# A change to a kernel

A Trainium2 kernel in Tile for eight cores. Each change is traced through the code before it is run; then its result is given, and at the end why.

## The inputs

From the reference program:

~~~python
D_MODEL = 1024
BATCH = 1
SEQ = 256
DEPTH = 1
DEC_BATCH = 1
DEC_SEQ = 2048
PAST_LEN = 128
GRID_W = 64
WIN_ROWS = 8
WIN_COLS = 16
NA_HEADS = 8
NA_HEAD_DIM = D_MODEL // 16
NA_WIDTH = NA_HEADS * NA_HEAD_DIM
F_GROUPS = 8
F_GROUP_DIM = D_MODEL // 16
F_WIDTH = F_GROUPS * F_GROUP_DIM
MIX_WIDTH = NA_WIDTH + F_WIDTH
IN_WIDTH = 4 * NA_WIDTH + 2 * F_WIDTH
Q_BLOCK_COLS = 16
N_COL_BLOCKS = GRID_W // Q_BLOCK_COLS
K_SLAB_COLS = 2 * Q_BLOCK_COLS
RMS_EPS = 1e-6
NEG_INF = -1e30
kernel_name = 'hybrid_na_fourier_encoder'
_drawn_inputs = setup_float32
def setup_float32(seed: int = 0) -> dict:
    key = jax.random.key(0)
    ks = jax.random.split(key, 12)
    f32 = jnp.float32
    nrm = lambda k, shp: jax.random.normal(k, shp, f32)
    return {
        'x_prompt': nrm(ks[0], (BATCH, SEQ, D_MODEL)),
        'x_sample': nrm(ks[1], (DEC_BATCH, DEC_SEQ, D_MODEL)),
        'w_in': nrm(ks[2], (DEPTH, D_MODEL, IN_WIDTH)) * D_MODEL ** -0.5,
        'rpb': nrm(ks[3], (DEPTH, NA_HEADS, 2 * WIN_ROWS - 1, 2 * WIN_COLS - 1)) * 0.5,
        'w_fourier': nrm(ks[4], (DEPTH, F_WIDTH, F_WIDTH)) * F_WIDTH ** -0.5,
        'b_fourier': nrm(ks[5], (DEPTH, F_WIDTH)) * 0.01,
        'g_pre': 1.0 + 0.1 * nrm(ks[6], (DEPTH, D_MODEL)),
        'g_na': 1.0 + 0.1 * nrm(ks[7], (DEPTH, NA_WIDTH)),
        'g_f': 1.0 + 0.1 * nrm(ks[8], (DEPTH, F_WIDTH)),
        'w_out': nrm(ks[9], (DEPTH, MIX_WIDTH, D_MODEL)) * MIX_WIDTH ** -0.5,
        'g_post': 1.0 + 0.1 * nrm(ks[10], (DEPTH, D_MODEL)),
    }
def setup_float32(seed=0):
    import zlib
    import numpy as np
    out = dict(_drawn_inputs(seed))
    spreads = {}
    factors = {'b_fourier': 7.811}
    for name, (base, spread) in spreads.items():
        noise = np.random.default_rng([zlib.crc32(name.encode()), seed]).standard_normal(out[name].shape)
        drawn = base * np.exp(spread * noise) if base else spread * noise
        out[name] = __import__('jax').numpy.asarray(drawn.astype(out[name].dtype))
    for name, factor in factors.items():
        out[name] = (out[name] * factor).astype(out[name].dtype)
    return out
def setup_inputs():
    return {k: jnp.asarray(v).astype(jnp.bfloat16) for k, v in setup_float32(0).items()}
~~~

## The kernel

This version passes the check below. Parts that the changes do not touch are left out, as marked.

~~~python
import contextlib
import numpy as np
import ml_dtypes
from concourse import mybir
import concourse.bass as bass
from concourse.libnrt import get_dma_mask_from_physical, logical_to_physical_core_id
BF = mybir.dt.bfloat16
F32 = mybir.dt.float32
ALU = mybir.AluOpType
ACTF = mybir.ActivationFunctionType
EPS = 1e-6
BIG = 1e30
NWARM = 14
SW, SWP = 64, 128
NPA, NPP = 23 * SW, 7 * SWP
def input_shard_spec():
    c = ("core_a", "core_b", "hbm")
    return {
        "x_prompt": (None, c, None),
        "x_sample": (None, c, None),
        "rpb": (None, c, None, None),
    }
def phys_of(arm, r):
    lg = arm.logical - arm.logical % 8 + r
    return logical_to_physical_core_id(lg, 0, trn_type="TRN2")
def bf(a):
    return np.ascontiguousarray(a).astype(ml_dtypes.bfloat16)
def make_consts():
    c = np.arange(64)
    ang = 2 * np.pi * np.outer(c, c) / 64
    C, S = np.cos(ang), np.sin(ang)
# ... lines 32 to 50 left out
    n1p = np.arange(128)[:, None]
    n1s = (s_ // 16 * 16 + s_ % 4 * 4 + s_ // 4 % 4)[:, None]
    G = np.zeros((128, 18, 2, 128))
    for n2 in range(18):
# ... lines 55 to 98 left out
    r = np.arange(128)
    mm = np.concatenate([r[:, None] % w == r[None, :] % w for w in (32, 64)], 1).astype(np.float32)
    return bf(np.eye(128)), bf(small), bf(G.reshape(128, 18 * 2 * 128)), mm, bf(ka.reshape(64, -1)), bf(qa.reshape(64, -1))
def kernel(tc, ins, outs):
# ... lines 103 to 111 left out
    NS = small_np.shape[1]
# ... lines 113 to 115 left out
    padd = nc.dram_tensor("padd", [16 * (NPA + 1)], BF)
    paddP = nc.dram_tensor("paddP", [64 * (NPP + 1)], BF)
    ET = mybir.EngineType
    BQ, BK, BV, BZA, BU, BZF = 0, 512, 1024, 1536, 2048, 2560
    V, S, P, T = nc.vector, nc.scalar, nc.gpsimd, nc.tensor
    with contextlib.ExitStack() as st:
        pool = st.enter_context(tc.sbuf_pool(name="sb", bufs=1))
        wpool = st.enter_context(tc.sbuf_pool(name="wp", bufs=1))
        rot = st.enter_context(tc.sbuf_pool(name="rot", bufs=2))
        rot3 = st.enter_context(tc.sbuf_pool(name="rot3", bufs=3))
        pj_pool = st.enter_context(tc.psum_pool(name="pj", bufs=3))
        qk_pool = st.enter_context(tc.psum_pool(name="qk", bufs=2))
        py_pool = st.enter_context(tc.psum_pool(name="py", bufs=3))
        pj = lambda: pj_pool.tile([128, 512], F32, name="pj")
        py = lambda: py_pool.tile([128, 512], F32, name="py")
        nbank = [0]
        def bank():
            nbank[0] += 1
            return (pj, qk)[nbank[0] // 2 % 2]()
        qk = lambda: qk_pool.tile([128, 512], F32, name="qk")
        st.enter_context(tc.manual_schedule(engines={ET.PE, ET.Activation, ET.DVE, ET.Pool, ET.SP}))
        def sbt(shape, dt, name):
            return pool.tile(shape, dt, name=name)
# ... lines 139 to 144 left out
        vt = sbt([16, 128], BF, "vt")
        gna = sbt([128, 4], BF, "gna")
        wuk, wqv = (wpool.tile([128, 16, 512], BF, name=n) for n in ("wuk", "wqv"))
        W = {BU: wuk[:, 0:8], BK: wuk[:, 8:16], BQ: wqv[:, 0:8], BV: wqv[:, 8:16]}
        W.update({b_: wpool.tile([128, 8, 512], BF, name=f"w{b_}")[:] for b_ in (BZA, BZF)})
        Gs = wpool.tile([128, 18, 2, 128], BF, name="Gs")
# ... lines 151 to 155 left out
        xrP = sbt([128, 256], BF, "xrP")
        mm_ = sbt([128, 256], F32, "mm_")
        chC, chP, W2, W2l = small[:, 0:64], small[:, 64:320], small[:, 320:384], small[:, 384:448]
        ones = small[:, 448:449]
        hT = sbt([128, 8, 288], BF, "hT")
        src = {t: sbt([128, 4, 288], BF, "s_" + t) for t in "kqv"}
        su, sup = sbt([128, 4, 256], BF, "su"), sbt([128, 4, 32], BF, "sup")
# ... lines 163 to 165 left out
        us = wpool.tile([128, 8, 256], BF, name="us")
        up = sbt([128, 8, 32], BF, "up")
        zs = sbt([128, 8, 288], BF, "zs")
        vecs = sbt([128, 16], F32, "vecs")
        halfg = sbt([128, 8], F32, "halfg")
        nhalf = sbt([128, 1], F32, "nhalf")
        yT = sbt([64, 4, 8, 64], BF, "yT")
# ... lines 173 to 186 left out
        xsc = wpool.tile([128, 3, 1024], BF, name="xsc")
# ... lines 188 to 191 left out
        nc.sync.dma_start(out=idt[:], in_=id_d[:])
        hold = [None]
        def load(out, in_):
            d = nc.sync.dma_start(out=out, in_=in_)
            if hold[0] is not None:
                tc.add_manual_dep(d.ins, hold[0].ins.name, mybir.DependencyInfo(mybir.DependencyClass.Sync, mybir.DependencyReason.DATA), reason="let the exchange go first")
                hold[0] = None
            return d
        def load_w(base, k0=0, k1=8):
            load(W[base][:, k0:k1], w_in.rearrange("(k p) n -> p k n", p=128)[:, k0:k1, base:base + 512])
        load_w(BU, 0, 4)
        nc.sync.dma_start(out=vt[0:8], in_=ins["g_pre"][0].rearrange("(k p) -> k p", p=128))
        nc.sync.dma_start(out=vt[8:12], in_=ins["b_fourier"][0].rearrange("(k p) -> k p", p=128))
        nc.sync.dma_start(out=vt[12:16], in_=ins["g_f"][0].rearrange("(k p) -> k p", p=128))
        load_w(BU, 4, 8)
        load_w(BK)
        nc.sync.dma_start(out=rp[:], in_=ins["rpb"][0].rearrange("a b c -> a (b c)").to_broadcast([64, 465]))
        load_w(BQ)
        nc.sync.dma_start(out=gna[:], in_=ins["g_na"][0].rearrange("(q j) -> q j", j=4))
        V.memset(warm[:], 0.0)
        actw = sbt([128, 1], F32, "actw")
        S.activation(out=actw[:], in_=warm[:, 0:1], func=ACTF.Exp)
        V.memset(nhalf[:], -0.5)
        P.memset(pad[:], 0.0)
        wps = py()
        for i in range(NWARM):
            T.matmul(wps[:], lhsT=warm[:, 0:128], rhs=warm[:], start=True, stop=True)
        def rsqrt(out, ss, n, Pn=128):
            t = rot3.tile([128, 1], F32, name="rs_t")
            V.tensor_scalar(out=t[:Pn], in0=ss, scalar1=1.0 / n, scalar2=EPS, op0=ALU.mult, op1=ALU.add)
            P.tensor_tensor(out=out, in0=t[:Pn], in1=nhalf[:Pn], op=ALU.pow)
        xt = [(xn[:, 0], 128), (xn[:, 1], 128), (xpn[:], 32)]
        ssh = sbt([128, 4], F32, "ssh")
        def rms(i):
            xa, Pn = xt[i]
            S.activation(out=xsc[:Pn, i, 0:512], in_=xa[:, 0:512], func=ACTF.Square, scale=1.0 / 32, accum_out=ssx[:Pn, i:i + 1])
            V.tensor_tensor_reduce(out=xsc[:Pn, i, 512:1024], in0=xa[:, 512:1024], in1=xa[:, 512:1024], scale=1.0 / 1024, scalar=EPS, op0=ALU.mult, op1=ALU.add, accum_out=ssh[:Pn, i:i + 1])
            P.tensor_tensor(out=ssx[:Pn, i:i + 1], in0=ssx[:Pn, i:i + 1], in1=ssh[:Pn, i:i + 1], op=ALU.add)
            P.tensor_tensor(out=inv[:Pn, i:i + 1], in0=ssx[:Pn, i:i + 1], in1=nhalf[:Pn], op=ALU.pow)
        for i in (2, 0, 1):
            rms(i)
        pv = qk()[:].bitcast(BF)
        phs = [pj()[:].bitcast(BF) for _ in range(3)]
        def xscale(i):
            xa, Pn = xt[i]
            V.tensor_scalar(out=xsc[:Pn, i], in0=xa, scalar1=inv[:Pn, i:i + 1], scalar2=None, op0=ALU.mult)
            for k in range(8):
                ph = phs[k // 3]
                o = (k % 3) * 288 + 128 * i
                T.transpose(ph[:, o:o + Pn], xsc[:Pn, i, k * 128:(k + 1) * 128], ident[:Pn, :Pn])
# ... lines 242 to 244 left out
        xscale(1)
        V.tensor_copy(out=vecs[:], in_=pv[:, 0:16])
        for k in range(8):
            pin = phs[k // 3][:, (k % 3) * 288:(k % 3 + 1) * 288]
            if k % 5 in (1, 3):
                S.activation(out=hT[:, k], in_=pin, func=ACTF.Copy, scale=vecs[:, k:k + 1])
            else:
                V.tensor_scalar(out=hT[:, k], in0=pin, scalar1=vecs[:, k:k + 1], scalar2=None, op0=ALU.mult)
        rpv = rp[:].rearrange("p (a b) -> p a b", b=31)
        V.tensor_scalar(out=pad[:, 0:NPA].rearrange("p (a b) -> p a b", b=SW)[:, 4:19, 16:47], in0=rpv, scalar1=-1.0, scalar2=None, op0=ALU.mult)
        V.tensor_scalar(out=pad[:, NPA:].rearrange("p (a b) -> p a b", b=SWP)[:, :, 48:79], in0=rpv[:, 4:11], scalar1=-1.0, scalar2=None, op0=ALU.mult)
        def loads_bias():
            load(padd[:].rearrange("(q n) -> q n", q=16)[:, 0:NPA], pad[0:16, 0:NPA])
            load(paddP[:].rearrange("(q n) -> q n", q=64)[:, 0:NPP], pad[:, NPA:])
            load(small[:], small_d[:])
            load_w(BV)
        def loads_raw():
            rawf = raw[:].rearrange("p a b -> p (a b)")[:, 0:15 * SW + 48]
            for R2 in range(2):
                load(rawf[64 * R2:64 * R2 + 64], bass.AP(padd, (7 - 4 * R2) * SW + 15, [[NPA, 16], [-SW, 4], [1, 15 * SW + 48]]))
            rawPf = rawP[:].rearrange("p a b -> p (a b)")[:, 0:5 * SWP + 64]
            for rr in range(2):
                load(rawPf[64 * rr:64 * rr + 64], bass.AP(paddP, (1 - rr) * SWP + 63, [[NPP, 64], [1, 5 * SWP + 64]]))
        def loads_G():
            load(Gs[:].rearrange("p a b c -> p (a b c)"), G_d[:])
        def loads_aug():
            load(kd[64:128].rearrange("p a b -> p (a b)"), ka_d[:])
            load(q2[64:128].rearrange("p a b -> p (a b)"), qa_d[:])
        def loads_zw():
            load_w(BZF)
            load_w(BZA)
            wfv = ins["w_fourier"][0].rearrange("(R c) n -> R c n", R=8)
            load(wf[:, 0], wfv[:, 2:33:2])
            load(wf[:, 1], wfv[:, 62:30:-2])
            load(wf[:, 2], wfv[:, 1:32:2])
            load(wf[:, 3], wfv[:, 63:32:-2])
            load(wf[15:128:16, 1], wfv[:, 0])
        def loads_out():
            load(wo[:, 4:8], wov[512:1024].rearrange("(k p) n -> p k n", p=128))
            load(wo[:, 0:4], wov[0:512].rearrange("(q j) n -> q j n", j=4))
            load(mm_[:], mm_d[:])
            for n in range(2):
                load(gpost[64 * n:64 * n + 64], ins["g_post"][:, 512 * n:512 * n + 512].to_broadcast([64, 512]))
                for r in range(4):
                    load(xr[64 * n + 16 * r:64 * n + 16 * r + 16], xs.rearrange("(r j c) d -> r c j d", r=4, j=4)[r, :, :, 512 * n:512 * n + 512])
            for g in range(4):
                load(gpostP[32 * g:32 * g + 32], ins["g_post"][:, 256 * g:256 * g + 256].to_broadcast([32, 256]))
                load(xrP[32 * g:32 * g + 32], xp[:, 256 * g:256 * g + 256])
        ev_n = [0]
        def evac(out, in_, scale=None):
            ev_n[0] += 1
            if ev_n[0] % 2:
                if scale is None:
                    V.tensor_copy(out=out, in_=in_)
                else:
                    V.tensor_scalar(out=out, in0=in_, scalar1=scale, scalar2=None, op0=ALU.mult)
            else:
                S.activation(out=out, in_=in_, func=ACTF.Copy, scale=1.0 if scale is None else scale)
        def reuse(name, shape=(128, 8, 512)):
            t = wpool.tile(list(shape), BF, name=name)
            return t[:].rearrange("p a b -> p (a b)")
        shared = [kd[:], qd[:], vd[:], us[:], up[:], fx[:], fxP[:]]
        with tc.collective(replica_groups=G8, shared_outs=shared, sems=7) as cc:
            def send(n, out, in_, pat, **kw):
                inc = cc.remote_dma_broadcast_einops(out, in_, remote_sem=cc.sems[n], rearrange=pat, **kw)
                hold[0] = cc.last_trigger
                cc.wait_inc(cc.sems[n], inc, acquire=[out])
            PAT = "R (S p) j f -> S (j p) R f"
            def proj(t, base, k_outer=False):
                if k_outer:
                    ps = [qk(), qk(), py(), py()]
                    for k in range(8):
                        for j in range(4):
                            T.matmul(ps[j][:, 0:288], lhsT=W[base][:, k, j:512:4], rhs=hT[:, k], start=(k == 0), stop=(k == 7))
                    for j in range(4):
                        evac(su[:, j].rearrange("p (a r b) -> p a b r", a=4, r=4), ps[j][:, 0:256].rearrange("p (a b r) -> p a b r", a=4, r=4))
                    for j in range(4):
                        evac(sup[:, j], ps[j][:, 256:288])
                else:
                    for j in range(4):
                        p = bank()
                        for k in range(8):
                            T.matmul(p[:, 0:288], lhsT=W[base][:, k, j:512:4], rhs=hT[:, k], start=(k == 0), stop=(k == 7))
                        evac(src[t][:, j], p[:, 0:288], -0.125 if t == "q" else None)
            loads_bias()
            loads_raw()
            loads_G()
            loads_aug()
            proj("u", BU, True)
            send(0, us[0:64], su[:], PAT, sizes={"S": 8})
            send(1, up[0:64], sup[:], PAT, sizes={"S": 8})
            P.memset(vd[64:128], 0.0)
            proj("k", BK)
            send(2, kd[0:64], src["k"][:], PAT, sizes={"S": 8})
            proj("q", BQ)
            send(3, qd[0:64], src["q"][:], PAT, sizes={"S": 8})
            P.tensor_copy(out=raw2[:].rearrange("p a t r -> p a r t"), in_=raw[:].rearrange("p (a r) t -> p a r t", r=4)[:, :, :, 0:48])
            proj("v", BV)
            hold[0] = None
            send(4, vd[0:64], src["v"][:], PAT, sizes={"S": 8})
            loads_zw()
            loads_out()
            P.tensor_copy(out=q2[0:64, 16:18].rearrange("p a (s f) -> p (a s) f", f=32), in_=qd[0:64, :, 256:288])
            for j in range(4):
                P.tensor_copy(out=q2[0:64, 4 * j:4 * j + 4].rearrange("p i (s f) -> p (i s) f", f=64), in_=qd[0:64, :, 64 * j:64 * j + 64])
            abyy = reuse("wuk", (128, 16, 512))
            AB = abyy[:, 0:1024].rearrange("p (a b) -> p a b", b=64)
            ABP = sbt([128, 2, 256], BF, "ABP")
            yy = abyy[:, 4096:8192]
            Yt = yy[:, 0:2048].rearrange("p (i n r c) -> p i n r c", i=16, n=16, r=2)
            YT = yy[:, 2048:4096].rearrange("p (a b) -> p a b", b=128)
            usf = us[:].rearrange("p a b -> p (a b)")
            upf = up[:].rearrange("p a b -> p (a b)")
            for g in range(2):
                p = bank()
                for e in range(8):
                    n2 = 8 * g + e
                    T.matmul(p[:, 64 * e:64 * e + 64], lhsT=usf[0:64, n2:2048:16], rhs=chC[0:64], start=True, stop=True)
                evac(AB[:, 8 * g:8 * g + 8], p[:].rearrange("p (a b) -> p a b", a=8))
            p = bank()
            for e in range(2):
                T.matmul(p[:, 256 * e:256 * e + 256], lhsT=upf[0:64, e:256:2], rhs=chP[0:64], start=True, stop=True)
            evac(ABP[:], p[:].rearrange("p (a b) -> p a b", a=2))
            for g in range(4):
                p = bank()
                for e in range(4):
                    n2 = 4 * g + e
                    o = p[:, 128 * e:128 * e + 128]
                    T.matmul(o[:, 0:64], lhsT=Gs[:, n2, 0], rhs=AB[:, n2], start=True, stop=True)
                    T.matmul(o[:, 64:128], lhsT=Gs[:, n2, 1], rhs=AB[:, n2], start=True, stop=True)
                pin = p[:].rearrange("p (n i c) -> p n i c", n=8, i=16)
                o = Yt[:, :, 4 * g:4 * g + 4].rearrange("p i n r c -> p (n r) i c")
                evac(o, pin)
            p = bank()
            o = p[0:64, 0:256]
            A0, B0, mB0 = ABP[:, 0, 0:64], ABP[:, 0, 64:128], ABP[:, 0, 128:192]
            A1, B1, mB1, mA1 = (ABP[:, 1, 64 * i:64 * i + 64] for i in range(4))
            for e, (la, lb) in enumerate(((A1, mB1), (mA1, B1))):
                for i, (l, g_) in enumerate(((A0, Gs[:, 16, 0]), (mB0, Gs[:, 16, 1]), (la, Gs[:, 17, 0]), (lb, Gs[:, 17, 1]))):
                    T.matmul(o[:, 128 * e:128 * e + 128], lhsT=l, rhs=g_, start=(i == 0), stop=(i == 3))
            evac(yfP_src[:], o)
            for g in range(2):
                p = bank()[:].bitcast(BF)
                for i in range(8):
                    T.transpose(p[:, 128 * i:128 * i + 128], Yt[:, 8 * g + i].rearrange("p a b c -> p (a b c)"), ident)
                evac(YT[:, 8 * g:8 * g + 8], p[:].rearrange("p (a b) -> p a b", b=128))
            for g in range(4):
                p = bank()
                ne = 4 if g < 3 else 3
                T.matmul(p[0:64, 0:128 * ne], lhsT=W2, rhs=YT[:, 4 * g:4 * g + ne], start=True, stop=True)
                if g == 3:
                    T.matmul(p[0:64, 384:512], lhsT=W2l, rhs=YT[:, 15], start=True, stop=True)
                evac(yf_src[:, 4 * g:4 * g + 4], p[0:64].rearrange("p (a b) -> p a b", b=128))
            send(5, fx[:].rearrange("p a b -> p (a b)").rearrange("p (a b) -> p a b", b=128), yf_src[:], "R (S j) i f -> S (R i) j f", sizes={"S": 8})
            send(6, fxP[:], yfP_src[:].rearrange("p (S f) -> p S f", S=8), "R (j p) S f -> S (R p) j f", sizes={"j": 4})
        CS = (0, 8, 24, 32)
        def vprompt():
            p = pj()[:].bitcast(BF)
            for a in range(2):
                T.matmul(p[:, 64 * a:64 * a + 64], lhsT=vp[:, 128 * a:128 * a + 128], rhs=ident[:, 0:64], is_transpose=True)
            V.tensor_copy(out=vS[:, 32:34, 0:64], in_=p[:, 0:128].rearrange("p (a b) -> p a b", b=64))
        vsp = {}
        def vs_pe(j):
            p = vsp[j] = pj()[:].bitcast(BF)
            for R in range(8):
                T.matmul(p[:, 64 * R:64 * R + 64], lhsT=vd[:, R, 4 * CS[j]:4 * CS[j] + 128], rhs=ident[:, 0:64], is_transpose=True)
        def vs_ev(j):
            S.activation(out=vS[:, 8 * j:8 * j + 8, 0:64], in_=vsp[j][:, 0:512].rearrange("p (a b) -> p a b", b=64), func=ACTF.Copy)
        rcs = [reuse(n, (128, 16, 512)).rearrange("p (r n) -> p r n", r=8) for n in ("wuk", "wqv")]
        rcP = reuse("us", (128, 8, 256)).rearrange("p (r n) -> p r n", r=8)
        def slot(c, r):
            if c == 4:
                return rcP[:, r]
            return rcs[c // 2][64 * (c % 2):64 * (c % 2) + 64, r]
# ... lines 419 to 427 left out
        with tc.collective(replica_groups=G8, shared_outs=[ya[:], yaP[:], rcP] + rcs, sems=11) as cc:
            def send(n, out, in_, pat, **kw):
                inc = cc.remote_dma_broadcast_einops(out, in_, remote_sem=cc.sems[n], rearrange=pat, **kw)
                cc.wait_inc(cc.sems[n], inc, acquire=[out])
            def gather(c):
                per = 16 if c == 4 else 32
                for arm in tc.SwitchCoreId([ET.Pool], n=128):
                    r = arm.logical % 8
                    me, t = phys_of(arm, r), phys_of(arm, 0)
                    m = get_dma_mask_from_physical(me, t)
                    kw = dict(remote_sem=cc.sems[5 + c], local_sem=cc.sems[10], pid=t % 8, routing_id=arm.pa.rid, dma_engine_mask=m)
                    if c == 4:
                        cc.remote_dma(slot(c, r), mine[c][:], **kw)
                    elif r != 0:
                        for n in range(2):
                            cc.remote_dma(slot(c, r)[:, 512 * n:512 * n + 512], mine[c][64 * n:64 * n + 64], **kw)
                    if c == 3:
                        cc.wait_inc(cc.sems[10], (9 if r else 1) * bin(m).count("1"), acquire_for_writing=[t_[:] for t_ in mine], block_collective=True)
                    if r == 0:
                        cc.wait_inc(cc.sems[5 + c], (4 if c == 4 else 3) * per + 4 * per // 2, acquire=[slot(c, q) for q in range(0 if c == 4 else 1, 8)])
                for arm in tc.SwitchCoreId([ET.SP], n=128):
                    if arm.logical % 8 == 0:
                        if c < 4:
                            for n in range(2):
                                nc.sync.dma_start(out=o1own[c, :, :, 512 * n:512 * n + 512], in_=mine[c][64 * n:64 * n + 64])
                        for r in range(4):
                            if c == 4:
                                nc.sync.dma_start(out=o0[r], in_=rcP[32 * r:32 * r + 32])
                            else:
                                h = 64 * (c % 2) + 16 * r
                                nc.sync.dma_start(out=o1[c, r, :, 1:8], in_=rcs[c // 2][h:h + 16, 1:8])
            tiles = [("p", 0), ("p", 1)] + [("s", j, i) for j in range(4) for i in range(4)]
            NB = 3
            Pt = [sbt([128, 512], BF, f"P{i}") for i in range(NB)]
            state = {}
            def s_qk(i):
                t = tiles[i]
                ps = qk()
                if t[0] == "s":
# ... lines 467 to 470 left out
                    bias = raw2[:, ch0:ch0 + b - a, t0:t0 + 32].rearrange("p a t r -> p a (t r)")
                    T.matmul(ps[:, 0:n], lhsT=q2[:, 4 * j + ii], rhs=kd[:, a:b, 4 * CS[j]:4 * CS[j] + 128], start=True, stop=True)
                    vsl = [8 * j + R for R in range(a, b)]
                    w = 128
                else:
                    n, w = 256, 64
                    bias = rawP[:, 2 - 2 * t[1]:6 - 2 * t[1], 0:64]
                    T.matmul(ps[:, 0:n], lhsT=q2[:, 16 + t[1]], rhs=kd[:, :, 256:288], start=True, stop=True)
                    vsl = [32, 33]
                state[i] = dict(n=n, vsl=vsl, ps=ps, bias=bias, w=w)
            def s_min(i):
                d = state[i]
                n, w, ps, bias = d["n"], d["w"], d["ps"], d["bias"]
                Lt = rot.tile([128, 512], F32, name="Lt")
                mn = rot3.tile([128, 1], F32, name="mn")
                g3 = lambda x: x[:, 0:n].rearrange("p (a b) -> p a b", b=w)
                V.tensor_tensor_reduce(out=g3(Lt), in0=g3(ps), in1=bias, scale=1.0, scalar=3e38, op0=ALU.add, op1=ALU.min, accum_out=mn[:])
                d.update(Lt=Lt, mn=mn)
            def s_exp(i):
                d = state[i]
                n = d["n"]
                rs = rot.tile([128, 1], F32, name="rs")
                S.activation(out=Pt[i % NB][:, 0:n], in_=d["Lt"][:, 0:n], func=ACTF.Exp, bias=d["mn"][:], scale=-1.0, accum_out=rs[:])
                d["rs"] = rs
            def s_norm(i, between):
                d = state[i]
                rr = rot.tile([128, 1], F32, name="rr")
                V.reciprocal(out=rr[:], in_=d["rs"][:])
                between()
                dg = d["dg"] = rot3.tile([128, 128], BF, name="dg")
                V.tensor_scalar(out=dg[:], in0=ident, scalar1=rr[:], scalar2=None, op0=ALU.mult)
            def s_pt(i):
                d = state[i]
                d["py"] = py()
                p = d["py"]
                for m in range(len(d["vsl"])):
                    T.matmul(p[:, 128 * m:128 * m + 128], lhsT=Pt[i % NB][:, 128 * m:128 * m + 128], rhs=d["dg"][:], start=True, stop=True)
                PT = d["PT"] = rot3.tile([128, 512], BF, name="PT")
                S.activation(out=PT[:, 0:d["n"]], in_=p[:, 0:d["n"]], func=ACTF.Copy)
            def s_pv(i):
                for x in (0, 1):
                    state[i - 1 + x]["y"] = state[i]["py"][64 * x:64 * x + 64, 0:128]
                for m in range(4):
                    for x in (0, 1):
                        d = state[i - 1 + x]
                        if m < len(d["vsl"]):
                            T.matmul(d["y"], lhsT=vS[:, d["vsl"][m]], rhs=d["PT"][:, 128 * m:128 * m + 128], start=(m == 0), stop=(m == len(d["vsl"]) - 1), tile_position=(0, 64 * x))
            def s_y(i):
                t, y = tiles[i], state[i]["y"]
                if t[0] == "s":
                    o = yT[:, t[1], 2 * t[2]:2 * t[2] + 2].rearrange("p a b -> p (a b)")
                else:
                    o = yTP[:, 4 * t[1]:4 * t[1] + 4].rearrange("p a b -> p (a b)")
                V.tensor_copy(out=o, in_=y)
                PA = "R (j p) S f -> S (R p) j f"
                if i == 1:
                    send(4, yaP[:], yTP[:], PA, sizes={"j": 4})
                elif t[0] == "s" and t[2] == 3:
                    send(t[1], ya[:, t[1]], yT[:, t[1]], PA, sizes={"j": 4})
            fd = {}
            def z_pe(m):
                p = fd["z", m] = pj()
                for k in range(8):
                    lw = W[BZA][:, k, m:512:4] if m < 4 else W[BZF][:, k, 128 * (m - 4):128 * (m - 4) + 128]
                    T.matmul(p[:, 0:288], lhsT=lw, rhs=hT[:, k], start=(k == 0), stop=(k == 7))
            def z_ev(m):
                p = fd["z", m]
                th = rot.tile([128, 288], BF, name="th")
                sg = rot.tile([128, 288], BF, name="sg")
                S.activation(out=th[:], in_=p[:, 0:288], func=ACTF.Tanh, scale=0.5)
                V.scalar_tensor_tensor(out=sg[:], in0=th[:], scalar=1.0, in1=p[:, 0:288], op0=ALU.add, op1=ALU.mult)
                g = halfg[:, 4 + m:5 + m] if m < 4 else halfg[:, m - 4:m - 3]
                if m < 4:
                    P.tensor_scalar(out=zs[:, m], in0=sg[:], scalar1=g, scalar2=None, op0=ALU.mult)
                else:
                    P.tensor_scalar(out=zs[:, m, 0:256].rearrange("p (a r c) -> p a r c", a=4, r=4), in0=sg[:, 0:256].rearrange("p (a c r) -> p a r c", a=4, r=4), scalar1=g, scalar2=None, op0=ALU.mult)
                    P.tensor_scalar(out=zs[:, m, 256:288], in0=sg[:, 256:288], scalar1=g, scalar2=None, op0=ALU.mult)
            def yf_pe(m):
                p = fd["f", m] = pj()
                for j in range(4):
                    T.matmul(p[:, 0:256], lhsT=wf[:, j, 128 * m:128 * m + 128], rhs=fx[:, j].rearrange("p (r a c) -> p a r c", r=4, a=4), start=(j == 0), stop=(j == 3))
                for j in range(4):
                    T.matmul(p[:, 256:288], lhsT=wf[:, j, 128 * m:128 * m + 128], rhs=fxP[:, j], start=(j == 0), stop=(j == 3))
            def yf_ev(m):
                p = fd["f", m]
                bfv = vecs[:, 8 + m:9 + m]
                V.scalar_tensor_tensor(out=mf[:, m], in0=p[:, 0:288], scalar=bfv, in1=zs[:, 4 + m], op0=ALU.add, op1=ALU.mult)
            def yf_late(m):
                S.activation(out=sqf[:, m], in_=fd["f", m][:, 0:288], func=ACTF.Square, bias=vecs[:, 8 + m:9 + m])
            def grp(c):
                return (4, 32, 256) if c == 4 else (2, 64, 512)
            def tok(t, j, c):
                return t[:, j, 256:288] if c == 4 else t[:, j, 64 * c:64 * c + 64]
            def mm_tok(p, lh, rhs, c, js=range(4)):
                G, nt, _ = grp(c)
                for j in js:
                    for g in range(G):
                        T.matmul(p[nt * g:nt * g + nt], lhsT=lh(j), rhs=rhs(j, g), start=(j == 0), stop=(j == 3), tile_position=(0, nt * g))
            def rs_n(out, in_, n):
                w = in_.shape[-1]
                t = rot3.tile([128, w], F32, name=f"rs{w}")
                V.tensor_scalar(out=t[:], in0=in_, scalar1=1.0 / n, scalar2=EPS, op0=ALU.mult, op1=ALU.add)
                P.tensor_tensor(out=out, in0=t[:], in1=nhalf[:].to_broadcast([128, w]), op=ALU.pow)
            def os_pe():
                p = fd["os"] = pj()
                for c in range(5):
                    mm_tok(p[:, c:c + 1], lambda j: tok(sqf, j, c), lambda j, g: ones, c)
            def os_ev():
                rs_n(inf[:], fd["os"][:, 0:5], 512)
            def of_pe(c, js=range(4)):
                w = grp(c)[2]
                if 0 in js:
                    fd["of", c] = pj()
                p = fd["of", c]
                mm_tok(p[:, 0:w], lambda j: tok(mf, j, c), lambda j, g: wo[:, 4 + j, w * g:w * g + w], c, js)
            def of_ev(c):
                w = grp(c)[2]
                S.activation(out=of[c], in_=fd["of", c][:, 0:w], func=ACTF.Copy, scale=inf[:, c:c + 1])
            fs = {}
            def fb(c):
                nt = grp(c)[1]
                sqa = rot3.tile([128, 4, 64], BF, name="sqa")
                ma = rot3.tile([128, 4, 64], BF, name="ma")
                fs[c] = dict(sq=sqa[:, :, 0:nt], ma=ma[:, :, 0:nt], ya=yaP[:] if c == 4 else ya[:, c])
                fq(c)
            def rc(t, c):
                return t if c == 4 else t.rearrange("p j (r c) -> p j c r", r=4)
            def cr(t, c):
                return t if c == 4 else t.rearrange("p j (c r) -> p j c r", r=4)
            def fa(c):
                d = fs[c]
                zv = zs[:, 0:4, 256:288] if c == 4 else zs[:, 0:4, 64 * c:64 * c + 64]
                V.tensor_tensor(out=rc(d["ma"], c), in0=cr(d["ya"], c), in1=cr(zv, c), op=ALU.mult)
            def fq(c):
                if c in (2, 3):
                    S.activation(out=rc(fs[c]["sq"], c), in_=cr(fs[c]["ya"], c), func=ACTF.Square)
                else:
                    P.tensor_tensor(out=rc(fs[c]["sq"], c), in0=cr(fs[c]["ya"], c), in1=cr(fs[c]["ya"], c), op=ALU.mult)
            def fs_pe(c):
                p = fs[c]["ps"] = (qk if c in (2, 3) else pj)()
                mm_tok(p[:, 0:1], lambda j: fs[c]["sq"][:, j], lambda j, g: ones, c)
                fs[c]["ina"] = rot.tile([128, 1], F32, name="ina")
            def fs_ev(c):
                rs_n(fs[c]["ina"][:], fs[c]["ps"][:, 0:1], 512)
            def fm_pe(c):
                w = grp(c)[2]
                p = fs[c]["pm"] = pj()
                mm_tok(p[:, 0:w], lambda j: fs[c]["ma"][:, j], lambda j, g: wo[:, j, w * g:w * g + w], c)
            def fm_o(c):
                d = fs[c]
                w = grp(c)[2]
                o = d["o"] = rot.tile([128, 512], F32, name="o")[:, 0:w]
                d["junk"] = rot.tile([128, 512], BF, name="junk")[:, 0:w]
                d["ss"] = rot.tile([128, 1], F32, name="ss")
                V.scalar_tensor_tensor(out=o, in0=d["pm"][:, 0:w], scalar=d["ina"][:], in1=of[c], op0=ALU.mult, op1=ALU.add)
            def fm_op(c, eng):
                d = fs[c]
                d["op"] = rot.tile([128, 512], F32, name="op")[:, 0:grp(c)[2]]
                eng.tensor_tensor(out=d["op"], in0=d["o"], in1=gpostP[:] if c == 4 else gpost[:], op=ALU.mult)
            def fm_ev(c):
                fm_o(c)
                fm_op(c, P)
            def fm_late(c):
                d = fs[c]
                h = 288 if c == 3 else grp(c)[2]
                S.activation(out=d["junk"][:, 0:h], in_=d["o"][:, 0:h], func=ACTF.Square, accum_out=d["ss"][:])
                if c == 3:
                    d["ss2"] = rot.tile([128, 1], F32, name="ss2")
                    V.tensor_tensor_reduce(out=d["junk"][:, h:512], in0=d["o"][:, h:512], in1=d["o"][:, h:512], scale=1.0, scalar=0.0, op0=ALU.mult, op1=ALU.add, accum_out=d["ss2"][:])
            def fr_bank(c):
                fs[c]["pr"] = (qk if c in (2, 3, 4) else pj)()
            def fr_pe(c):
                if "pr" not in fs[c]:
                    fr_bank(c)
                p = fs[c]["pr"]
                parts = ["ss", "ss2"] if c == 3 else ["ss"]
                for n in parts:
                    T.matmul(p[:, 0:1], lhsT=mm_[:, 0:128] if c == 4 else mm_[:, 128:256], rhs=fs[c][n][:], start=(n == "ss"), stop=(n == parts[-1]))
            def fr_ev(c):
                fs[c]["ino"] = rot.tile([128, 1], F32, name="ino")
                rs_n(fs[c]["ino"][:], fs[c]["pr"][:, 0:1], 1024)
            def fo(c):
                d = fs[c]
                V.scalar_tensor_tensor(out=mine[c][:], in0=d["op"], scalar=d["ino"][:], in1=xrP[:] if c == 4 else xr[:, c], op0=ALU.mult, op1=ALU.add)
                gather(c)
            V.tensor_scalar(out=halfg[:, 0:4], in0=vecs[:, 12:16], scalar1=0.5, scalar2=None, op0=ALU.mult)
            V.tensor_scalar(out=halfg[:, 4:8], in0=gna[:], scalar1=0.5, scalar2=None, op0=ALU.mult)
            nop = lambda *a: None
            FL = {"ra": (fr_bank, nop, nop), "z": (z_pe, z_ev, nop), "yf": (yf_pe, yf_ev, yf_late), "os": (os_pe, os_ev, nop), "of": (of_pe, nop, of_ev), "fq": (nop, fb, nop), "fa": (nop, fa, nop), "fs": (fs_pe, fs_ev, nop), "fm": (fm_pe, fm_ev, fm_late), "fr": (fr_pe, fr_ev, nop), "fo": (nop, fo, nop), "vs": (vs_pe, nop, vs_ev)}
            plan = """z4|z5|z6|z7|yf0|yf1 vs1|yf2|yf3 vs2|fq4 z0|z1 os|fq0 z2 vs3 fs4|z3 fs0|fa0 fa4 of0|fm0 fq1|fa1 ra0 of1 fr0|fs1 fo0 fm1|of4 fr1"""
            sched = {}
            for i, fl in enumerate(plan.split("|")):
                sched[i] = [(f.rstrip("01234567"), *(int(c) for c in f[-1:] if c.isdigit())) for f in fl.split()]
            NT = len(tiles)
            s_qk(0)
            for i in range(len(sched)):
                if i == 2:
                    V.tensor_copy(out=vp[:].rearrange("p (s f) -> p s f", f=32), in_=vd[:, :, 256:288])
                def ys():
                    if 0 <= i - 4 < NT and i % 2:
                        s_y(i - 5)
                        s_y(i - 4)
# ... lines 673 to 685 left out
                for f in post:
                    if f[0] == "of":
                        of_ev(*f[1:])
                if 0 <= i - 2 < NT:
                    s_pt(i - 2)
# ... lines 691 to 699 left out
                for f in sched.get(i, []):
                    FL[f[0]][0](*f[1:])
            def warm_pe(n):
                p = py()
                for _ in range(n):
                    T.matmul(p[:], lhsT=warm[:, 0:128], rhs=warm[:], start=True, stop=True)
            s_norm(15, lambda: (s_y(12), s_y(13)))
            s_min(17)
            fr_ev(1)
            s_exp(16)
            s_exp(17)
            s_pt(15)
            of_ev(4)
            fm_pe(4)
            s_norm(16, nop)
            s_pt(16)
            of_pe(2, (0,))
            s_norm(17, nop)
            fb(2)
            s_pt(17)
            of_pe(2, (1,))
            fo(1)
            fm_o(4)
            fa(2)
            s_pv(15)
            of_pe(2, (2,))
            fs_pe(2)
            of_pe(2, (3,))
            fm_late(4)
            fm_op(4, P)
            s_y(14)
            s_y(15)
            fs_ev(2)
            s_pv(17)
            s_y(16)
            s_y(17)
            fm_pe(2)
            of_pe(3, (0,))
            fr_pe(4)
            of_pe(3, (1, 2, 3))
            of_ev(2)
            fm_o(2)
            fr_ev(4)
            fm_op(2, V)
            fm_late(2)
            warm_pe(1)
            fr_pe(2)
            warm_pe(1)
            fr_ev(2)
            fo(4)
            fb(3)
            fa(3)
            of_ev(3)
            fs_pe(3)
            fm_pe(3)
            fs_ev(3)
            fo(2)
            fm_o(3)
            fm_late(3)
            fm_op(3, P)
            fr_pe(3)
            fr_ev(3)
            fo(3)
~~~

## The check

Each version is built for the chip and then run in the instruction-level simulator with its race detector on. The run must end, and the outputs must be finite and agree with the reference within bounds. A version can fail by a data race, a semaphore race, a deadlock, NaN or inf, wrong values, a read of memory that it has not written, or a refusal by the build. The simulator fills memory that was never written with NaN and refuses most reads of bytes that still belong to an earlier tile. Tile gives a tile its slot at its first write; tiles of one tag take their slots in the order in which the code first writes them, while other ready work may be reordered; a deadlock over slots is found when the kernel is built.

## Change 1, to the kernel above

~~~diff
--- before.py
+++ after.py
@@ -271,7 +271,6 @@
             load(kd[64:128].rearrange("p a b -> p (a b)"), ka_d[:])
             load(q2[64:128].rearrange("p a b -> p (a b)"), qa_d[:])
         def loads_zw():
-            load_w(BZF)
             load_w(BZA)
             wfv = ins["w_fourier"][0].rearrange("(R c) n -> R c n", R=8)
             load(wf[:, 0], wfv[:, 2:33:2])
@@ -330,6 +329,7 @@
             loads_raw()
             loads_G()
             loads_aug()
+            load_w(BZF, 0, 4)
             proj("u", BU, True)
             send(0, us[0:64], su[:], PAT, sizes={"S": 8})
             send(1, up[0:64], sup[:], PAT, sizes={"S": 8})
@@ -338,6 +338,7 @@
             send(2, kd[0:64], src["k"][:], PAT, sizes={"S": 8})
             proj("q", BQ)
             send(3, qd[0:64], src["q"][:], PAT, sizes={"S": 8})
+            load_w(BZF, 4, 8)
             P.tensor_copy(out=raw2[:].rearrange("p a t r -> p a r t"), in_=raw[:].rearrange("p (a r) t -> p a r t", r=4)[:, :, :, 0:48])
             proj("v", BV)
             hold[0] = None
@@ -347,6 +348,26 @@
             P.tensor_copy(out=q2[0:64, 16:18].rearrange("p a (s f) -> p (a s) f", f=32), in_=qd[0:64, :, 256:288])
             for j in range(4):
                 P.tensor_copy(out=q2[0:64, 4 * j:4 * j + 4].rearrange("p i (s f) -> p (i s) f", f=64), in_=qd[0:64, :, 64 * j:64 * j + 64])
+            fd = {}
+            def z_pe(m):
+                p = fd["z", m] = pj()
+                for k in range(8):
+                    lw = W[BZA][:, k, m:512:4] if m < 4 else W[BZF][:, k, 128 * (m - 4):128 * (m - 4) + 128]
+                    T.matmul(p[:, 0:288], lhsT=lw, rhs=hT[:, k], start=(k == 0), stop=(k == 7))
+            def z_ev(m):
+                p = fd["z", m]
+                th = rot.tile([128, 288], BF, name="th")
+                sg = rot.tile([128, 288], BF, name="sg")
+                S.activation(out=th[:], in_=p[:, 0:288], func=ACTF.Tanh, scale=0.5)
+                V.scalar_tensor_tensor(out=sg[:], in0=th[:], scalar=1.0, in1=p[:, 0:288], op0=ALU.add, op1=ALU.mult)
+                g = halfg[:, 4 + m:5 + m] if m < 4 else halfg[:, m - 4:m - 3]
+                if m < 4:
+                    P.tensor_scalar(out=zs[:, m], in0=sg[:], scalar1=g, scalar2=None, op0=ALU.mult)
+                else:
+                    P.tensor_scalar(out=zs[:, m, 0:256].rearrange("p (a r c) -> p a r c", a=4, r=4), in0=sg[:, 0:256].rearrange("p (a c r) -> p a r c", a=4, r=4), scalar1=g, scalar2=None, op0=ALU.mult)
+                    P.tensor_scalar(out=zs[:, m, 256:288], in0=sg[:, 256:288], scalar1=g, scalar2=None, op0=ALU.mult)
+            V.tensor_scalar(out=halfg[:, 0:4], in0=vecs[:, 12:16], scalar1=0.5, scalar2=None, op0=ALU.mult)
+            V.tensor_scalar(out=halfg[:, 4:8], in0=gna[:], scalar1=0.5, scalar2=None, op0=ALU.mult)
             abyy = reuse("wuk", (128, 16, 512))
             AB = abyy[:, 0:1024].rearrange("p (a b) -> p a b", b=64)
             ABP = sbt([128, 2, 256], BF, "ABP")
@@ -383,11 +404,14 @@
                 for i, (l, g_) in enumerate(((A0, Gs[:, 16, 0]), (mB0, Gs[:, 16, 1]), (la, Gs[:, 17, 0]), (lb, Gs[:, 17, 1]))):
                     T.matmul(o[:, 128 * e:128 * e + 128], lhsT=l, rhs=g_, start=(i == 0), stop=(i == 3))
             evac(yfP_src[:], o)
+            z_pe(4)
             for g in range(2):
                 p = bank()[:].bitcast(BF)
                 for i in range(8):
                     T.transpose(p[:, 128 * i:128 * i + 128], Yt[:, 8 * g + i].rearrange("p a b c -> p (a b c)"), ident)
                 evac(YT[:, 8 * g:8 * g + 8], p[:].rearrange("p (a b) -> p a b", b=128))
+            z_ev(4)
+            z_pe(5)
             for g in range(4):
                 p = bank()
                 ne = 4 if g < 3 else 3
@@ -395,6 +419,7 @@
                 if g == 3:
                     T.matmul(p[0:64, 384:512], lhsT=W2l, rhs=YT[:, 15], start=True, stop=True)
                 evac(yf_src[:, 4 * g:4 * g + 4], p[0:64].rearrange("p (a b) -> p a b", b=128))
+            z_ev(5)
             send(5, fx[:].rearrange("p a b -> p (a b)").rearrange("p (a b) -> p a b", b=128), yf_src[:], "R (S j) i f -> S (R i) j f", sizes={"S": 8})
             send(6, fxP[:], yfP_src[:].rearrange("p (S f) -> p S f", S=8), "R (j p) S f -> S (R p) j f", sizes={"j": 4})
         CS = (0, 8, 24, 32)
@@ -527,24 +552,6 @@
                     send(4, yaP[:], yTP[:], PA, sizes={"j": 4})
                 elif t[0] == "s" and t[2] == 3:
                     send(t[1], ya[:, t[1]], yT[:, t[1]], PA, sizes={"j": 4})
-            fd = {}
-            def z_pe(m):
-                p = fd["z", m] = pj()
-                for k in range(8):
-                    lw = W[BZA][:, k, m:512:4] if m < 4 else W[BZF][:, k, 128 * (m - 4):128 * (m - 4) + 128]
-                    T.matmul(p[:, 0:288], lhsT=lw, rhs=hT[:, k], start=(k == 0), stop=(k == 7))
-            def z_ev(m):
-                p = fd["z", m]
-                th = rot.tile([128, 288], BF, name="th")
-                sg = rot.tile([128, 288], BF, name="sg")
-                S.activation(out=th[:], in_=p[:, 0:288], func=ACTF.Tanh, scale=0.5)
-                V.scalar_tensor_tensor(out=sg[:], in0=th[:], scalar=1.0, in1=p[:, 0:288], op0=ALU.add, op1=ALU.mult)
-                g = halfg[:, 4 + m:5 + m] if m < 4 else halfg[:, m - 4:m - 3]
-                if m < 4:
-                    P.tensor_scalar(out=zs[:, m], in0=sg[:], scalar1=g, scalar2=None, op0=ALU.mult)
-                else:
-                    P.tensor_scalar(out=zs[:, m, 0:256].rearrange("p (a r c) -> p a r c", a=4, r=4), in0=sg[:, 0:256].rearrange("p (a c r) -> p a r c", a=4, r=4), scalar1=g, scalar2=None, op0=ALU.mult)
-                    P.tensor_scalar(out=zs[:, m, 256:288], in0=sg[:, 256:288], scalar1=g, scalar2=None, op0=ALU.mult)
             def yf_pe(m):
                 p = fd["f", m] = pj()
                 for j in range(4):
@@ -632,20 +639,17 @@
                 fm_op(c, P)
             def fm_late(c):
                 d = fs[c]
-                h = 288 if c == 3 else grp(c)[2]
-                S.activation(out=d["junk"][:, 0:h], in_=d["o"][:, 0:h], func=ACTF.Square, accum_out=d["ss"][:])
                 if c == 3:
-                    d["ss2"] = rot.tile([128, 1], F32, name="ss2")
-                    V.tensor_tensor_reduce(out=d["junk"][:, h:512], in0=d["o"][:, h:512], in1=d["o"][:, h:512], scale=1.0, scalar=0.0, op0=ALU.mult, op1=ALU.add, accum_out=d["ss2"][:])
+                    V.tensor_tensor_reduce(out=d["junk"], in0=d["o"], in1=d["o"], scale=1.0, scalar=0.0, op0=ALU.mult, op1=ALU.add, accum_out=d["ss"][:])
+                else:
+                    S.activation(out=d["junk"], in_=d["o"], func=ACTF.Square, accum_out=d["ss"][:])
             def fr_bank(c):
                 fs[c]["pr"] = (qk if c in (2, 3, 4) else pj)()
             def fr_pe(c):
                 if "pr" not in fs[c]:
                     fr_bank(c)
                 p = fs[c]["pr"]
-                parts = ["ss", "ss2"] if c == 3 else ["ss"]
-                for n in parts:
-                    T.matmul(p[:, 0:1], lhsT=mm_[:, 0:128] if c == 4 else mm_[:, 128:256], rhs=fs[c][n][:], start=(n == "ss"), stop=(n == parts[-1]))
+                T.matmul(p[:, 0:1], lhsT=mm_[:, 0:128] if c == 4 else mm_[:, 128:256], rhs=fs[c]["ss"][:], start=True, stop=True)
             def fr_ev(c):
                 fs[c]["ino"] = rot.tile([128, 1], F32, name="ino")
                 rs_n(fs[c]["ino"][:], fs[c]["pr"][:, 0:1], 1024)
@@ -653,11 +657,9 @@
                 d = fs[c]
                 V.scalar_tensor_tensor(out=mine[c][:], in0=d["op"], scalar=d["ino"][:], in1=xrP[:] if c == 4 else xr[:, c], op0=ALU.mult, op1=ALU.add)
                 gather(c)
-            V.tensor_scalar(out=halfg[:, 0:4], in0=vecs[:, 12:16], scalar1=0.5, scalar2=None, op0=ALU.mult)
-            V.tensor_scalar(out=halfg[:, 4:8], in0=gna[:], scalar1=0.5, scalar2=None, op0=ALU.mult)
             nop = lambda *a: None
             FL = {"ra": (fr_bank, nop, nop), "z": (z_pe, z_ev, nop), "yf": (yf_pe, yf_ev, yf_late), "os": (os_pe, os_ev, nop), "of": (of_pe, nop, of_ev), "fq": (nop, fb, nop), "fa": (nop, fa, nop), "fs": (fs_pe, fs_ev, nop), "fm": (fm_pe, fm_ev, fm_late), "fr": (fr_pe, fr_ev, nop), "fo": (nop, fo, nop), "vs": (vs_pe, nop, vs_ev)}
-            plan = """z4|z5|z6|z7|yf0|yf1 vs1|yf2|yf3 vs2|fq4 z0|z1 os|fq0 z2 vs3 fs4|z3 fs0|fa0 fa4 of0|fm0 fq1|fa1 ra0 of1 fr0|fs1 fo0 fm1|of4 fr1"""
+            plan = """z6|z7|z0|z1|yf0|yf1 vs1|yf2|yf3 vs2|fq4 z2|z3 os|fq0 vs3 fs4 of0|fa0 fa4 of4 fs0|fm0 fm4|fq1 ra0 fr0 fr4|fo0 fa1 of1|fs1 fo4 fm1|fr1"""
             sched = {}
             for i, fl in enumerate(plan.split("|")):
                 sched[i] = [(f.rstrip("01234567"), *(int(c) for c in f[-1:] if c.isdigit())) for f in fl.split()]
@@ -709,24 +711,20 @@
             s_exp(16)
             s_exp(17)
             s_pt(15)
-            of_ev(4)
-            fm_pe(4)
+            of_pe(2, (0, 1))
             s_norm(16, nop)
             s_pt(16)
-            of_pe(2, (0,))
+            of_pe(2, (2,))
             s_norm(17, nop)
             fb(2)
             s_pt(17)
-            of_pe(2, (1,))
+            of_pe(2, (3,))
             fo(1)
-            fm_o(4)
             fa(2)
             s_pv(15)
-            of_pe(2, (2,))
+            of_pe(3, (0,))
             fs_pe(2)
-            of_pe(2, (3,))
-            fm_late(4)
-            fm_op(4, P)
+            of_ev(2)
             s_y(14)
             s_y(15)
             fs_ev(2)
@@ -734,24 +732,20 @@
             s_y(16)
             s_y(17)
             fm_pe(2)
-            of_pe(3, (0,))
-            fr_pe(4)
             of_pe(3, (1, 2, 3))
-            of_ev(2)
             fm_o(2)
-            fr_ev(4)
             fm_op(2, V)
             fm_late(2)
             warm_pe(1)
             fr_pe(2)
-            warm_pe(1)
-            fr_ev(2)
-            fo(4)
+            warm_pe(2)
             fb(3)
             fa(3)
+            fr_ev(2)
             of_ev(3)
             fs_pe(3)
             fm_pe(3)
+            warm_pe(4)
             fs_ev(3)
             fo(2)
             fm_o(3)
~~~

### Trace

1. Hunks, in order.
 - `loads_zw` loses `load_w(BZF)`.
 - `load_w(BZF, 0, 4)` goes before `proj("u")` and `load_w(BZF, 4, 8)` after `send(3)`. They touch tile `w2560`, the SP queue and `hold`.
 - `fd`, `z_pe`, `z_ev` and the two `halfg` writes move into the first collective.
 - `z_pe(4)`, `z_ev(4)`, `z_pe(5)`, `z_ev(5)` go between the Fourier stages: tag `pj`, tags `th` and `sg`, and `zs[:, 4:6]`.
 - The old definitions go.
 - `fm_late(3)` becomes one Vector reduce; `ss2` goes and `fr_pe` is one matmul.
 - `plan` is rewritten, with chunk 4 inside the loop.
 - The tail loses chunk 4, moves `of_pe(2)`, `of_pe(3)`, `of_ev(2)` and `fr_ev(2)`, and changes the warm matmuls.

2. BZF load. Do the halves cover the tile? `W[base][:, k0:k1]` with 0:4 and 4:8 gives all eight k blocks. Both precede `z_pe(4)`, and Tile derives the wait from the write. The first call meets `hold[0]` None. The second meets the trigger of `send(3)`, adds a Sync edge and clears it. Can SP hang there? That trigger needs `src["q"]`, hence BQ, whose load is far earlier on SP. `raw2` on Pool needs `raw`, also loaded earlier. `proj("v")` needs BV, loaded in `loads_bias`. No cycle. After `send(4)` the first held load is now `load_w(BZA)`, as intended.

3. Early names. `halfg` reads `vecs`, written by `V.tensor_copy(out=vecs[:], in_=pv[:, 0:16])`, and `gna`, loaded near the top. `hT` is finished before the projections. `zs`, `halfg` and `rot` are made above the collective. `z_pe(4)` reads only BZF and `hT`, neither of which is under the reused names `wuk`, `wqv`, `us` that are printed. `fd` is a variable of `kernel`, so `yf_pe` still finds it.

4. PSUM in the Fourier part. `pj` has 3 slots. z4 holds one over two `bank()` calls, each evacuated at once; at most two of those are `pj`, so three suffice. z5 holds one over four `bank()` calls, of which two are `pj`. `evac` parity is untouched because `z_ev` does not call it. Banks are separate tiles, so accesses to different live tiles meet in no bank, and inside one tile Tile serialises the engines: the Trainium skill's PSUM page makes same-bank access by two engines at once an error, and a live tile here has a bank of its own. Pool reads only `sg` and `halfg`, both SBUF.

5. Does Pool's z work block `send(5)`? `zs[:, 5]` needs z5, which needs BZF 4:8, held only by the earlier `send(3)` trigger. It closes without a cycle.

6. Plan stages. The old plan has 17 entries, 0 to 16; the new one also 17: 4 yf0, 7 yf3, 8 z2, 9 z3 os, 10 of0, 12 fm0 fm4, 16 fr1. Lines 673 to 685 and 691 to 699 are left out; the tail's `fr_ev(1)` and old `of_ev(4)` after stage 16 show that evacuation follows one iteration later.

7. Producers under that reading.
 - os: pe at 9, `inf` written at 10; of0 pe at 10, `of_ev(0)` at 11, after `inf`.
 - fq4: `fb(4)` at 9, fs4 pe at 10, `ina[4]` at 11.
 - fq0: `fb(0)` at 11 (send 0 is issued at i=9 by `s_y(5)`), fs0 pe at 11, `ina[0]` at 12.
 - fa0 and fa4 at 12, needing `zs[:, 3]` from z3, evacuated at 10. fm0 and fm4 pe at 12.
 - of4 pe at 11, evacuated at 12; `fm_ev(0)` and `fm_ev(4)` at 13.
 - fr0 and fr4 pe at 13 after `fm_late`; `ino` at 14. `fo(0)` at 15, `fo(4)` at 16.
 - `s_y(9)` at i=13 sends chunk 1; `fb(1)` at 14, `fa(1)` and `of_ev(1)` at 15, fs1 and fm1 pe at 15, `fm_ev(1)` at 16, fr1 pe at 16.
 Every read has its writer earlier. All eight chunk-4 calls removed from the tail have a counterpart: of4, fm4 (covering `fm_o`, `fm_op`, `fm_late`), fr4 (pe and ev) and fo4.

8. Two-slot tags.
 - `o`: 0, 4, 1, 2, 3; `o[1]` at 16 needs `o[0]`, last read at 13.
 - `op`: `op[1]` at 16 needs `op[0]`, read by `fo(0)` at 15; `op[2]` in the tail needs `op[4]`, read by `fo(4)` at 16; `op[3]` needs `fo(1)`, earlier in the tail.
 - `ss`: `ss[1]` at 16 needs fr0 of 13; `ss[3]` needs fr1 of 16.
 - `ino`: `fr_ev(1)` needs `fo(0)`; `fr_ev(2)` needs `fo(4)`; `fr_ev(3)` needs `fo(1)`.
 - `ina[1]` at 16 needs `ina[4]`, read at 13.
 All precede their users.

9. PSUM in the loop. Stage 10 opens `vs3`, `fs4` and `of0`: exactly three `pj`. Stage 9's z3 and os are evacuated in iteration 10 ahead of it; stage 11's two follow the evacuations of iteration 11. Stage 13: `fr_bank(4)` takes `qk`, which has 2 slots shared with the scores. Could this jam? A score tile is freed by `s_min`, and the fr4 tile by `fr_ev(4)` in iteration 14; a later `s_qk` waits on Vector work whose inputs (scores already issued, fr4) stand earlier on TensorE. The exact place of `s_qk` is in left-out lines, but the printed reads give no backward edge.

10. Tail. `of_pe(2)` runs j as (0,1),(2),(3), `of_pe(3)` as (0),(1,2,3): start at j=0 and stop at j=3 stay single, in different banks. Peak `pj` is of2, of3, fm2: three, with fr1's freed by `fr_ev(1)`. `of_ev(2)` and `fs_ev(2)` come before `fm_o(2)`; `fr_ev(2)` before `fo(2)`. Warm matmuls write a fresh `py` tile that nobody reads.

11. `fm_late(3)`: `d["junk"]` and `d["o"]` are already slices of 512 columns. One reduce with mult, add and seed 0.0 sums all 512 squares into `ss`, so the single start/stop matmul loses nothing. `ss2` has no other reader. Operands are SBUF and start at partition 0.

12. Gathers now go 0, 4, 1, 2, 3. Each receive uses `sems[5 + c]`, so order does not mix counts. `sems[10]` is awaited only at c=3, still last: 4 × 2 + 1 = 9 for r ≠ 0, 1 for r = 0. Could core 0's Pool, blocked in `gather(4)`, starve the others? They reach `fo(4)` needing sends 4, 0 and 1, issued by core 0 at i = 5, 9 and 13, before it blocks. `send(2)` is in the tail, and nobody needs it sooner.

13. Weighing: no fault was met. The riskiest new access is the fr4 `qk` tile inside the score rotation, closed by `fr_ev(4)` in iteration 14 reading `fs[c]["pr"][:, 0:1]`; next is the three-`pj` stage 10. Left-out loop lines keep some doubt. The version is expected to pass.

Verdict before the run: it passes the check (chance of passing: 83 in 100).

### Result

The version passed the check.

## Why change 1 passed

A near version read memory that it had not written, or went out of bounds:

~~~text
concourse.bass_interp.WorkerFailure: Worker process crashed during simulation: 1 (exit code 1), 2 (exit code 1), 3 (exit code 1), 4 (exit code 1), 5 (exit code 1), 6 (exit code 1), 7 (exit code 1), 8 (exit code 1)
Worker 1 raised RuntimeError: Attempt to read data for sbuf tensor ma_1116 (id: 163) accessed memory that's uninitialized
(The other workers' errors are in this exception's `raised`, and on stderr.)
~~~

From that version to this one:

~~~diff
--- before.py
+++ after.py
@@ -660,5 +660,5 @@
             nop = lambda *a: None
             FL = {"ra": (fr_bank, nop, nop), "z": (z_pe, z_ev, nop), "yf": (yf_pe, yf_ev, yf_late), "os": (os_pe, os_ev, nop), "of": (of_pe, nop, of_ev), "fq": (nop, fb, nop), "fa": (nop, fa, nop), "fs": (fs_pe, fs_ev, nop), "fm": (fm_pe, fm_ev, fm_late), "fr": (fr_pe, fr_ev, nop), "fo": (nop, fo, nop), "vs": (vs_pe, nop, vs_ev)}
-            plan = """z6|z7|z0|z1|yf0|yf1 vs1|yf2|yf3 vs2|fq4 z2|z3 os|fq0 vs3 fs4 of0|fa4 of4 fs0|fa0 fm0 fm4|fq1 ra0 fr0 fr4|fo4 fa1 of1|fs1 fo0 fm1|fr1"""
+            plan = """z6|z7|z0|z1|yf0|yf1 vs1|yf2|yf3 vs2|fq4 z2|z3 os|fq0 vs3 fs4 of0|fa0 fa4 of4 fs0|fm0 fm4|fq1 ra0 fr0 fr4|fo0 fa1 of1|fs1 fo4 fm1|fr1"""
             sched = {}
             for i, fl in enumerate(plan.split("|")):
~~~

The tightest place is the gated attention tile `ma` of chunk 0 in the rewritten `plan`. `"fa": (nop, fa, nop)` does its work in the evacuation slot, one iteration after its plan stage, while `"fm": (fm_pe, ...)` issues its matmuls in its own stage through `FL[f[0]][0](*f[1:])`, printed as the loop's last lines. So `fa` must stand at least one stage before `fm` of the same chunk.

Here `fa0 fa4 of4 fs0` is stage 11 and `fm0 fm4` is stage 12: `fa(0)` and `fa(4)` run in iteration 12, and `fm_pe(0)` and `fm_pe(4)` follow. `fa1` at stage 14 leads `fm1` at 15 in the same way.

The near version had `fa4 of4 fs0|fa0 fm0 fm4`. There `fa(0)` ran in iteration 13, after `fm_pe(0)` had been issued with `fs[c]["ma"][:, j]` as its weights. The message, a read of uninitialized `ma_1116`, fits that tile, likely chunk 0's. The same edit also swaps `fo0` and `fo4`, which do not write `ma`.

The deciding rule comes from the code: the `FL` triples and the stage numbers. The message confirms what breaking it does.

On a chip. No chip run of this version is shown, and a pass in the simulator leaves that open.

The trace in hindsight. Step 7 decided it: "fa0 and fa4 at 12" with "fm0 and fm4 pe at 12" puts the writer first.

Step 12 is false where it has core 0's Pool "blocked in `gather(4)`". By default `cc.wait_inc` executes nothing and holds no engine, and `block_collective=True` stands only under `if c == 3`; at c = 4 later uses of `acquire` buffers wait. Its sum of 9 holds.

The order inside an iteration (steps 6, 7 and 9) rests partly on left-out lines. The pass settles, for the simulator, the doubts over the `qk` tile of fr4 and the three `pj` tiles of stage 10. Step 13 ranked these above the `fa0` and `fm0` spacing, where the near version broke.

To carry over. When a software-pipelined plan string is reordered, check for each chunk that a writer in the evacuation slot stands at least one stage before a reader in the issue slot.
